# A change to a kernel

A Trainium2 kernel in raw Bass for eight cores. Each change is traced through the code before it is run; then its result is given, and at the end why.

## The inputs

From the reference program:

~~~python
D_MODEL = 2048
BATCH = 4
SEQ = 2048
DEPTH = 1
DEC_BATCH = 128
DEC_SEQ = 4
PAST_LEN = 16384
SSM_WIDTH = D_MODEL // 2
SSM_HEADDIM = 64
SSM_HEADS = SSM_WIDTH // SSM_HEADDIM
SSM_GROUPS = 2
SSM_REP = SSM_HEADS // SSM_GROUPS
D_STATE = 128
CONV_WIDTH = 4
CONV_DIM = SSM_WIDTH + 2 * SSM_GROUPS * D_STATE
SSD_CHUNK = 128
ATT_WIDTH = D_MODEL - SSM_WIDTH
HEAD_DIM = 64
ATT_HEADS = ATT_WIDTH // HEAD_DIM
KV_HEADS = 2
KV_REP = ATT_HEADS // KV_HEADS
WINDOW = 128
ROT_DIM = HEAD_DIM // 4
ROPE_THETA = 500000.0
MIX_WIDTH = SSM_WIDTH + ATT_WIDTH
IN_DIM = SSM_WIDTH + CONV_DIM + SSM_HEADS + ATT_WIDTH + 2 * KV_HEADS * HEAD_DIM
N_MEM = 256
X_HEADS = 4
X_HEAD_DIM = 128
X_WIDTH = X_HEADS * X_HEAD_DIM
D_FF = -(-8 * D_MODEL // (3 * 256)) * 256
EPS = 1e-5
def setup_inputs(seed: int = 0) -> dict:
    key = jax.random.key(seed)
    ks = jax.random.split(key, 30)
    L = DEPTH
    n_buf = min(WINDOW, PAST_LEN)
    def nrm(k, shape, scale):
        return jax.random.normal(k, shape, jnp.float32) * scale
    def gain(k, shape):
        return 1.0 + 0.05 * jax.random.normal(k, shape, jnp.float32)
    dt0 = jnp.exp(jax.random.uniform(ks[13], (L, SSM_HEADS), jnp.float32,
                                     minval=math.log(1e-3), maxval=math.log(1e-1)))
    dt_bias = dt0 + jnp.log(-jnp.expm1(-dt0))
    a_log = jnp.log(jax.random.uniform(ks[14], (L, SSM_HEADS), jnp.float32, minval=1.0, maxval=16.0))
    return {
        'x_prompt': nrm(ks[0], (BATCH, SEQ, D_MODEL), 1.0),
        'x_sample': nrm(ks[1], (DEC_BATCH, DEC_SEQ, D_MODEL), 1.0),
        'mem_prompt': nrm(ks[2], (BATCH, N_MEM, D_MODEL), 1.0),
        'state_ssm': nrm(ks[3], (L, DEC_BATCH, SSM_HEADS, SSM_HEADDIM, D_STATE), 0.5),
        'state_conv': nrm(ks[4], (L, DEC_BATCH, CONV_WIDTH - 1, CONV_DIM), 1.0),
        'cache_swa_k': nrm(ks[5], (L, DEC_BATCH, n_buf, KV_HEADS, HEAD_DIM), 1.0),
        'cache_swa_v': nrm(ks[6], (L, DEC_BATCH, n_buf, KV_HEADS, HEAD_DIM), 1.0),
        'cache_mem_k': nrm(ks[7], (L, DEC_BATCH, N_MEM, X_HEADS, X_HEAD_DIM), 1.0),
        'cache_mem_v': nrm(ks[8], (L, DEC_BATCH, N_MEM, X_HEADS, X_HEAD_DIM), 1.0),
        'norm_mix': gain(ks[9], (L, D_MODEL)),
        'w_in': nrm(ks[10], (L, D_MODEL, IN_DIM), D_MODEL ** -0.5),
        'conv_w': nrm(ks[11], (L, CONV_WIDTH, CONV_DIM), CONV_WIDTH ** -0.5),
        'conv_b': nrm(ks[12], (L, CONV_DIM), 0.02),
        'dt_bias': dt_bias,
        'a_log': a_log,
        'd_skip': gain(ks[15], (L, SSM_HEADS)),
        'gate_norm': gain(ks[16], (L, SSM_WIDTH)),
        'sinks': nrm(ks[17], (L, ATT_HEADS), 0.5),
        'w_out': nrm(ks[18], (L, MIX_WIDTH, D_MODEL), MIX_WIDTH ** -0.5),
        'norm_mem': gain(ks[19], (L, D_MODEL)),
        'norm_x': gain(ks[20], (L, D_MODEL)),
        'w_xq': nrm(ks[21], (L, D_MODEL, X_WIDTH), D_MODEL ** -0.5),
        'w_xk': nrm(ks[22], (L, D_MODEL, X_WIDTH), D_MODEL ** -0.5),
        'w_xv': nrm(ks[23], (L, D_MODEL, X_WIDTH), D_MODEL ** -0.5),
        'w_xo': nrm(ks[24], (L, X_WIDTH, D_MODEL), X_WIDTH ** -0.5),
        'norm_ffn': gain(ks[25], (L, D_MODEL)),
        'w_gate': nrm(ks[26], (L, D_MODEL, D_FF), D_MODEL ** -0.5),
        'w_up': nrm(ks[27], (L, D_MODEL, D_FF), D_MODEL ** -0.5),
        'w_down': nrm(ks[28], (L, D_FF, D_MODEL), D_FF ** -0.5),
        'norm_final': gain(ks[29], (D_MODEL,)),
    }
~~~

## The kernel

This version passes the check below. Parts that the changes do not touch are left out, as marked.

~~~python
import math
import numpy as np
import concourse.bass as bass
import concourse.mybir as mybir
F32 = mybir.dt.float32
BF16 = mybir.dt.bfloat16
AF = mybir.ActivationFunctionType
ALU = mybir.AluOpType
D = 2048
NK = 16
SEQ = 2048
HALF = 1024
# ... lines 13 to 18 left out
COL_Z, COL_XBC, COL_DT, COL_Q, COL_K, COL_V = 0, 1024, 2560, 2576, 3600, 3728
IN_DIM = 3856
C_ID, C_TRI, C_U, C_ONES, C_TRI4, C_U4, C_BLK4, C_OH, C_MC = 0, 128, 256, 384, 512, 576, 640, 704, 720
NCONST = 724
# ... lines 23 to 26 left out
class Marks:
# ... lines 28 to 34 left out
    def sem(self, name):
# ... lines 36 to 39 left out
    def sig(self, name, *idx, by=1):
        s = self.sem(name)
        self.count[name] += by
        self.marks[(name,) + idx] = self.count[name]
        self.latest[name.split('.')[0]] = (s, self.count[name])
        return s, by
    def at(self, name, *idx):
        s = self.sem(name)
        if self.table is None:
            return s, 1
        return s, self.table[(name,) + idx]
    def last(self, engine):
        return self.latest[engine]
    def total(self, name):
        return self.sem(name), self.count[name]
# ... lines 55 to 67 left out
class Place:
# ... lines 69 to 81 left out
    def ring(self, name, k, shape, dtype):
        return [self.put("%s_%d" % (name, i), shape, dtype) for i in range(k)]
# ... lines 84 to 87 left out
ALL = (0, 1, 2, 3, 4, 5, 6, 7)
LO = (0, 1, 2, 3)
HI = (4, 5, 6, 7)
GROUPS = ((0, 512), (512, 512), (HALF, TS))
def build(table):
# ... lines 93 to 95 left out
    at, sig, last = E.at, E.sig, E.last
    pe, act, dve, pool, sp = nc.tensor, nc.scalar, nc.vector, nc.gpsimd, nc.sync
    def din(name, shape):
        return nc.dram_tensor(name, list(shape), F32, kind="ExternalInput").ap()
    def dout(name, shape):
        return nc.dram_tensor(name, list(shape), F32, kind="ExternalOutput").ap()
    xo = din("xo", [HALF, D])
    xpv = din("xpv", [HALF, D])
    xs = din("xs", [TS, D])
    mem = din("mem", [256, D])
    sssm = din("sssm", [NSB, 128, 1024])
    sconv = din("sconv", [128, 12 * 48])
    ck = din("ck", [NSB, 128, 128])
    cv = din("cv", [NSB, 128, 128])
    ckt = din("ckt", [128, NSB, 128])
    cmk = din("cmk", [NSB, 128, 1024])
    cmv = din("cmv", [NSB, 256, 512])
    consts = din("consts", [128, NCONST])
    selbd = din("selbd", [128, 1024])
    pc = din("pc", [128, NPC])
    nrm = din("nrm", [128, 64])
    convw = din("convw", [128, 60])
    hv = din("hv", [4, 16])
# ... lines 119 to 125 stand in the diff
    w_xq = din("w_xq", [128, NK, 512])
    w_xk = din("w_xk", [128, NK, 512])
    w_xv = din("w_xv", [128, NK, 512])
    w_xo = din("w_xo", [128, 4, D])
    w_gate = din("w_gate", [22, 128, NK, 256])
    w_up = din("w_up", [22, 128, NK, 256])
    w_down = din("w_down", [128, 44 * D])
# ... lines 133 to 149 left out
    M = Place(nc, SBUF_LO, SBUF_HI)
    cst = M.put("cst", [128, NCONST], F32)
# ... lines 152 to 154 left out
    hvs = M.put("hvs", [128, 4, 16], F32)
# ... lines 156 to 168 left out
    gn = M.put("gn", [128, 1024], F32)
# ... lines 170 to 180 left out
    identf, tri, Um = cst[:, C_ID:C_ID + 128], cst[:, C_TRI:C_TRI + 128], cst[:, C_U:C_U + 128]
    onesf, one_col = cst[:, C_ONES:C_ONES + 128], cst[:, C_ONES:C_ONES + 1]
    tri4, U4, blk4 = cst[0:TS, C_TRI4:C_TRI4 + 64], cst[0:TS, C_U4:C_U4 + 64], cst[0:TS, C_BLK4:C_BLK4 + 64]
    onehot, maskc = cst[0:TS, C_OH:C_OH + 16], cst[:, C_MC:C_MC + 4]
    dtb, dskip, flag = hvs[:, 0, :], hvs[:, 2, :], pcs[:, 160:161]
    T_AT = SBUF_HI - NK * TALL * 2
    hT = Place(nc, T_AT, SBUF_HI).put("hT", [128, NK, TALL], BF16)
    mixT = Place(nc, T_AT, SBUF_HI).put("mixT", [128, NK, TALL], BF16)
    R0 = M.top
# ... lines 190 to 196 stand in the diff
    xin = A.ring("xin", 2, [128, D], F32)
    xn = A.ring("xn", 2, [128, D], BF16)
    XP_AT = A.top
    xs_p = A.put("xs_p", [128, 8, 1024], BF16)
    XP_END = A.top
    Bt_p = A.put("Bt_p", [128, 8, 256], BF16)
    xw_p = A.put("xw_p", [128, 1024], BF16)
    dt_p = A.put("dt_p", [128, 8, 16], F32)
    dtA_p = A.put("dtA_p", [128, 8, 16], F32)
    kvp = A.put("kvp", [128, 2, 128], F32)
    kbp = A.put("kbp", [128, 128], BF16)
    cbuf = A.ring("cbuf", 2, [128, 3 + 512], F32)
    cacc = A.ring("cacc", 2, [128, 512], F32)
    xcb = A.ring("xcb", 2, [128, 512], BF16)
    och = A.put("och", [128, 12, 3], F32)
    ta = A.put("ta", [128, 128], F32)
# ... lines 213 to 218 stand in the diff
    xs_t = X.put("xs_t", [128, 9, 1024], BF16)
    Bt = X.put("Bt", [128, 9, 256], BF16)
    BT = X.put("BT", [128, 2, TALL], BF16)
    CT = X.put("CT", [128, 2, TALL], BF16)
    Q = Place(nc, XI_AT, XP_AT)
    kvt = Q.ring("kvt", 2, [128, 2, 128], F32)
    kbb = Q.ring("kbb", 2, [128, 128], BF16)
    sct = Q.put("sct", [128, 12, 48], F32)
    sch = Q.put("sch", [128, 12, 48], F32)
    cbs = Q.ring("cbs", 4, [128, 16, 7], F32)
    accs = Q.ring("accs", 4, [128, 16, 4], F32)
    sxc = Q.ring("sxc", 4, [128, TS], BF16)
    wz = [Place(nc, W_AT + 16384 * (1 + i), DK_AT).put("wz_%d" % i, [128, NK, 512], BF16) for i in range(2)]
    wq = [Place(nc, a, a + 16384).put("wq_%d" % i, [128, NK, 512], BF16) for i, a in enumerate((XP_AT, W_AT))]
# ... lines 233 to 235 left out
    Pp = S1.ring("Pp", 2, [128, 4, 128], BF16)
    YA_AT = S1.top
    yA = S1.ring("yA", 2, [128, 1024], F32)
# ... lines 239 to 242 left out
    Po = S1.ring("Po", 2, [128, 4, 128], BF16)
    S2 = Place(nc, XP_END, T_AT)
    xdt = S2.ring("xdt", 2, [128, 1024], BF16)
    xw = S2.put("xw", [128, 1024], BF16)
    hbf = S2.put("hbf", [128, 1024], BF16)
    ov = S2.ring("ov", 2, [128, 4, 65], F32)
    zs = S2.put("zs", [128, 1024], BF16)
    qbf = S2.ring("qbf", 2, [128, 512], BF16)
    qT = S2.ring("qT", 2, [128, 8, 128], BF16)
# ... lines 252 to 287 left out
    xin4 = C1.ring("xin4", 4, [128, 512], F32)
    C2 = Place(nc, W_AT + 32768, R_AT)
    xn1 = C2.ring("xn1", 2, [128, D], BF16)
    SG_AT = C2.top
    sg = C2.ring("sg", 2, [128, 512], F32)
    SG_END = C2.top
    PTs = C2.ring("PTs", 2, [128, 4, 2, 4], BF16)
    h2T, h3T = mixT, mixT
    mkvf = Place(nc, SG_AT, SG_END).ring("mkvf", 2, [128, 512], F32)
    memT = Place(nc, OX_AT, XR_AT).put("memT", [128, NK, 256], BF16)
    xin1 = Place(nc, XR_AT, W_AT).put("xin1", [128, D], F32)
    C3 = Place(nc, XR_AT, W_AT)
    PT = C3.ring("PT", 2, [128, 2, 512], BF16)
    rden = C3.ring("rden", 2, [128, 512], F32)
# ... lines 302 to 308 left out
    wgu = [F.put("w%s_%d" % (nm, i), [128, NK, 256], BF16) for i in range(2) for nm in ("g", "u")]
# ... lines 310 to 312 left out
    wd = G.ring("wd", 2, [128, 10, 256], BF16)
# ... lines 314 to 316 left out
    WB = {
        'dk': (wdk, w_dk), 'x0': (wxb[0], w_xbc[0]), 'x1': (wxb[1], w_xbc[1]), 'x2': (wxb[2], w_xbc[2]),
        'z0': (wz[0], w_z[0]), 'z1': (wz[1], w_z[1]), 'q0': (wq[0], w_q[0]), 'q1': (wq[1], w_q[1]),
        'wo0': (wblk[0], w_out[0]), 'wo1': (wblk[1], w_out[1]), 'wo2': (wblk[2], w_out[2]), 'wo3': (wblk[0], w_out[3]),
        'xk': (wblk[2], w_xk), 'xv': (wblk[0], w_xv), 'xq': (wblk[1], w_xq),
# ... lines 322 to 327 stand in the diff
        return WSEM[name], name
    ORDER = [(g, cc) for cs in (range(4), range(4, 8), range(8, 10)) for g in (0, 1) for cc in cs]
# ... lines 330 to 336 stand in the diff
        if i == 7:
            return kvo[:, 0, :], kvo[:, 1, :]
        if i == 8:
# ... lines 340 to 344 left out
        g, cc = ORDER[n]
# ... lines 346 to 356 left out
    NORM = {
# ... lines 358 to 365 left out
    def xn_of(tag, t):
        return xn[t % 2] if tag == 'in' else xn1[XN.index((tag, t)) % 2]
# ... lines 368 to 370 left out
    FR = (0, 1, 2, 3, 4, 5)
    R6 = (2, 3, 4, 5, 6, 7)
    RD, RS, RV, RL = (0, 1), (2, 3), (4, 5), (6, 7)
    def pe_bank(ring, key, freed):
        b, old = B.take(ring, key, freed)
        if old is not None:
            pe.wait_ge(*at(*old))
        return b
    def pe_acc(out, lhs, rhs, n=NK):
# ... lines 380 to 382 left out
    def ks(ap):
        return [ap[:, k] for k in range(ap.shape[1])]
    def pe_norm(tag, t, ring=ALL):
        rows = NORM[tag][t][0]
        src = xn_of(tag, t)
        pe.wait_ge(*at('act.xn', tag, t))
        for half in range(2):
            b = pe_bank(ring, ('ntr', tag, t, half), ('dve.nT', tag, t, half))
            pt = bankb(b).rearrange("p (k t) -> p k t", k=8)
            for k in range(8):
                kk = half * 8 + k
                i = pe.transpose(pt[:, k, 0:rows], src[0:rows, kk * 128:(kk + 1) * 128], identb[0:rows, 0:rows])
            i.then_inc(*sig('pe.ntr', tag, t, half))
    def pe_dt(tag, src, tiles):
        b = pe_bank(FR, ('dt', tag), ('dve.dt', 'dta', tag))
        for j, i in enumerate(tiles):
            rows = trows(i)
            m = pe_acc(bank(b)[0:rows, j * 16:j * 16 + 16], ks(src[:, :, i * 128:i * 128 + rows]), ks(wdk[:, :, 0:16]))
        m.then_inc(*sig('pe.dt', tag))
    def pe_kv(i):
        src = hTp[:, :, 896:1024] if i == 9 else own(i)
        rows = 128 if i == 9 else trows(i)
        b = pe_bank(FR, ('kv', i), ('act.kv', 'vf', i))
        pe_acc(bank(b)[0:rows, 0:256], ks(src), ks(wdk[:, :, 16:272])).then_inc(*sig('pe.kvp', 'kv', i))
    def pe_ktr(i):
        rows = 128 if i == 9 else trows(i)
# ... lines 409 to 426 stand in the diff
        g, cc = ORDER[n]
        if cc >= 10:
            return
        pe.wait_ge(*at('act.xc', n))
        b = pe_bank(FR, ('xtr', n), ('dve.xst', n))
        src = xc_of(n)
        for t in range(4):
            i = pe.transpose(bankb(b)[:, t * 128:(t + 1) * 128], src[:, t * 128:(t + 1) * 128], identb)
        i.then_inc(*sig('pe.xtr', n))
    def pe_xtrs(cc):
        pe.wait_ge(*at('act.sxc', cc))
        b = pe_bank(FR, ('xtrs', cc), ('dve.xss', cc))
        pe.transpose(bankb(b)[0:TS, 0:128], sxc_of(cc), identb).then_inc(*sig('pe.xtrs', cc))
    def pe_steps(tag, dtA, n, rows, tri_m, ones_m, ring):
        pe.wait_ge(*at('dve.dt', 'dtA', tag))
        b = pe_bank(ring, ('cs', tag), ('act.tot', tag))
# ... lines 443 to 451 left out
            m = pe.matmul(bank(6 + g), lhsT=Bt_p[:, c, g * 128:(g + 1) * 128], rhs=xw_p[:, g * 512:(g + 1) * 512],
                          start=(c == 0), stop=(c == 7))
        m.then_inc(*sig('pe.su', 'p', c))
# ... lines 455 to 480 stand in the diff
                pe_ktr(9)
            if m == 2:
                pe_steps('p', dtA_p.rearrange("p a b -> p (a b)"), 8, 128, tri, onesf, FR)
            if 5 <= m < 13:
                pe_psum_state(m - 5)
            if m > 0 and m % 8 == 7:
                for c4 in range(4):
                    pe_xs(cc - 3 + c4)
# ... lines 489 to 497 left out
            if m == 13:
                pe_steps('o', dtA_o[:, 0:8, :].rearrange("p a b -> p (a b)"), 8, 128, tri, onesf, FR)
            if m == 14:
                pe_steps('s', dtA_o[0:TS, 8, :], 1, TS, tri4, blk4, FR)
        pe_xtrs(8)
        pe_xtrs(9)
    def pe_q(i, h, part):
        rows = trows(i)
# ... lines 506 to 510 left out
        for k in range(8 * part, 8 * part + 8):
            m = pe.matmul(o, lhsT=own(i)[:, k], rhs=wq[h][:, k], start=(k == 0), stop=(k == NK - 1))
# ... lines 513 to 515 left out
        rows = trows(i)
# ... lines 517 to 526 left out
        rows = trows(i)
# ... lines 528 to 708 left out
    def pe_outproj():
        pe.wait_ge(*at('act.mx', 8))
        pe.wait_ge(*at('act.swa', 'am', 8))
        for blk in range(4):
            wb = wslot('wo%d' % blk)
            pe.wait_ge(*at(*wsem('wo%d' % blk)))
            for j, i in enumerate(T3 if blk == 3 else range(9)):
                rows = trows(i)
                b = pe_bank(ALL, ('wo', blk, i), ('dve.x1', blk, i))
                pe_acc(bank(b)[0:rows], ks(mixT[:, :, i * 128:i * 128 + rows]), ks(wb)).then_inc(*sig('pe.wo', blk, i))
# ... lines 719 to 722 left out
    def pe_memkv():
        pe.wait_ge(*at('dve.nT', 'mem', 1, 1))
        pe.wait_ge(*at(*wsem('xk')))
        for h in range(4):
            b = pe_bank(ALL, ('mkT', h), ('act.mem', 'mkT', h))
            pe_acc(bank(b)[:, 0:256], ks(wslot('xk')[:, :, h * 128:(h + 1) * 128]), ks(memT)).then_inc(*sig('pe.mem', 'mkT', h))
        for (nm, isv) in (('xk', 0), ('xv', 1)):
            pe.wait_ge(*at(*wsem(nm)))
            for mt in range(2):
                b = pe_bank(ALL, ('mkv', isv, mt), ('act.mem', 'mkv', isv, mt))
                pe_acc(bank(b), ks(memT[:, :, mt * 128:(mt + 1) * 128]), ks(wslot(nm))).then_inc(*sig('pe.mem', 'mkv', isv, mt))
    def pe_xq():
        wb = wslot('xq')
        pe.wait_ge(*at(*wsem('xq')))
        for gi in (2, 0, 1):
            g0, gsz = GROUPS[gi]
            pe.wait_ge(*at('dve.nT', 'x', (3, 7, 8)[gi], 1))
            for h in range(4):
                b = pe_bank(ALL, ('xq', h, gi), ('act.xq', h, gi))
                pe_acc(bank(b)[:, 0:gsz], ks(wb[:, :, h * 128:(h + 1) * 128]),
                       ks(h2T[:, :, g0:g0 + gsz])).then_inc(*sig('pe.xq', h, gi))
# ... lines 744 to 801 left out
        rows = trows(i)
# ... lines 803 to 821 left out
    def pe_ffn():
        n = 0
        m = 0
        for fb, nf in enumerate(FB):
            for blk in range(nf // 2):
                pe.wait_ge(*at('wg%d' % (n % 2), n))
                pe.wait_ge(*at('wu%d' % (n % 2), n))
                for c2 in range(2):
                    for gi, (g0, gsz) in enumerate(GROUPS):
                        if n == 0 and c2 == 0:
                            if gi == 2:
                                pe_norm('ffn', 8)
                            pe.wait_ge(*at('dve.nT', 'ffn', (3, 7, 8)[gi], 1))
                        b = pe_bank(ALL, ('fg', n, c2, gi), ('act.sg', n, c2, gi))
                        pe_acc(bank(b)[:, 0:gsz], ks(wg[n % 2][:, :, c2 * 128:(c2 + 1) * 128]),
                               ks(h3T[:, :, g0:g0 + gsz])).then_inc(*sig('pe.ffn', 'fg', n, c2, gi))
                        b = pe_bank(ALL, ('fu', n, c2, gi), ('dve.aT', n, c2, gi))
                        pe_acc(bank(b)[:, 0:gsz], ks(wu[n % 2][:, :, c2 * 128:(c2 + 1) * 128]),
                               ks(h3T[:, :, g0:g0 + gsz])).then_inc(*sig('pe.ffn', 'fu', n, c2, gi))
# ... lines 841 to 858 left out
        for q in range(2):
            b = pe_bank(ALL, ('fl', 8, q), ('dve.x4', 8, q))
            for c in range(4):
                mm = pe_acc(bank(b)[:, c * TS:(c + 1) * TS], ks(wdl[:, 2 + 2 * q + c // 2, :, c % 2 * 128:c % 2 * 128 + 128]),
                            ks(aT[:, 0:8, HALF:TALL]), 8)
# ... lines 864 to 889 left out
        pe_ffn()
    def act_norm_a(tag, t):
        rows, src = NORM[tag][t][0:2]
# ... lines 893 to 901 stand in the diff
                       bias=eps_t[0:rows]).then_inc(*sig('act.std', tag, t))
# ... lines 903 to 908 stand in the diff
        t1, t2 = ta[0:rows, 0:n * 16], tb[0:rows, 0:n * 16]
        act.wait_ge(*at('dve.dt', 'dta', tag))
        act.activation(out=t2, in_=t1, func=AF.Abs).then_inc(*sig('act.step'))
# ... lines 912 to 915 left out
    def act_xb(n):
        cc = ORDER[n][1]
        b = bank(B.of[('xb', n)])
        act.wait_ge(*at('pe.xb', n))
# ... lines 920 to 925 left out
        act.activation(out=cacc[n % 2], in_=b, func=AF.Identity, scale=cw[:, cc, 3:4],
                       bias=cw[:, cc, 4:5]).then_inc(*sig('act.tap', n))
    def act_xc(n):
        g, cc = ORDER[n]
# ... lines 930 to 963 left out
        rows = 128 if i == 9 else trows(i)
# ... lines 965 to 969 left out
        act.activation(out=kf[0:rows], in_=b[0:rows, 0:128], func=AF.Copy).then_inc(*sig('act.kv', 'kf', i))
        act.activation(out=vf[0:rows], in_=b[0:rows, 128:256], func=AF.Copy).then_inc(*sig('act.kv', 'vf', i))
    def act_front():
# ... lines 973 to 983 stand in the diff
        act.wait_ge(*at('cst2', 'all'))
        for n in range(NX):
            g, cc = ORDER[n]
# ... lines 987 to 994 left out
            if m >= 8 and m % 8 == 0:
                for c4 in range(4):
                    act_cbs(cc - 4 + c4)
            if m == 10:
                act_dt('o', 128, 8)
            if 11 <= m < 20:
                act_kv(m - 11)
# ... lines 1002 to 1010 stand in the diff
                act_steps_b('p', 8, 128, 0)
            if m >= 8 and m % 8 == 1:
                for c4 in range(4):
                    act_sxc((m // 8 - 1) * 4 + c4)
# ... lines 1015 to 1021 left out
            if n == 4:
                act.activation(out=a_neg, in_=hvs[:, 1, :], func=AF.Exp).then_inc(*sig('act.step', 'aexp'))
                act.activation(out=esink, in_=hvs[:, 3, :], func=AF.Exp).then_inc(*sig('act.step', 'esink'))
            if n - 1 in NA:
                act_norm_b('in', NA[n - 1])
            if n in NA:
                act_norm_a('in', NA[n])
        for c4 in range(8, 12):
            act_cbs(c4)
        act_xc(NX - 1)
        for c4 in range(8, 12):
            act_sxc(c4)
    def act_z(c, h):
        rows = trows(c)
# ... lines 1036 to 1040 left out
    def act_qc(i, h):
        rows = trows(i)
# ... lines 1043 to 1045 left out
        else:
            act.wait_ge(*at('pool.halo', NX - 1))
# ... lines 1048 to 1060 left out
        for nm, dst in (('sp', Pp), ('so', Po)):
# ... lines 1062 to 1140 left out
    def act_sample_swa():
# ... lines 1142 to 1150 left out
        for nm, dst in (('oc', oc_sb), ('dc', dc_sb), ('on', on_sb), ('dn', dn_sb)):
            for g in range(2):
                act.wait_ge(*at('pe.sw', nm, g))
                act.activation(out=dst[:, g * 512:(g + 1) * 512], in_=bank(B.of[(nm, g)])[0:64], func=AF.Copy).then_inc(*sig('act.sw', nm, g))
# ... lines 1155 to 1158 left out
    def act_norm(tag, t):
        n = XN.index((tag, t))
        if tag == 'x':
            act.wait_ge(*at('dve.x1', 3, t))
        elif tag == 'mem':
            act.wait_ge(*at('mem', t))
        else:
            act.wait_ge(*at('dve.x2', t, 3))
        if n >= 2:
            act.wait_ge(*at('pe.ntr', *XN[n - 2], 1))
# ... lines 1169 to 1260 left out
    def dve_rstd(tag, t):
        rows = NORM[tag][t][0] if tag != 'fin' else trows(TF[t])
        s4 = t % 4
        dve.wait_ge(*at('act.std', tag, t))
        dve.reciprocal(out=nst[0:rows, 8 + s4:9 + s4], in_=nst[0:rows, 4 + s4:5 + s4]).then_inc(*sig('dve.rstd', tag, t))
    def dve_nT(tag, t):
        rows, _, wi, dst, c0 = NORM[tag][t]
        for half in range(2):
            dve.wait_ge(*at('pe.ntr', tag, t, half))
            tt(dst[:, half * 8:half * 8 + 8, c0:c0 + rows],
               bankb(B.of[('ntr', tag, t, half)]).rearrange("p (k t) -> p k t", k=8)[:, :, 0:rows],
               bc(nrms[:, wi, half * 8:half * 8 + 8].unsqueeze(2), [128, 8, rows]), ALU.mult, 'dve.nT', tag, t, half)
# ... lines 1273 to 1289 left out
    def dve_kv(i):
        rows = 128 if i == 9 else trows(i)
        kf, vf = kv_dst(i)
        k3 = heads(kf[0:rows], 2)
        x1, x2 = k3[:, :, 0:8], k3[:, :, 8:16]
# ... lines 1295 to 1308 left out
        dve.tensor_copy(out=kbb_of(i)[0:rows], in_=kf[0:rows]).then_inc(*sig('dve.kv', 'kb', i))
# ... lines 1310 to 1312 left out
        rows = 128 if i == 9 else trows(i)
        dve.wait_ge(*at('pe.kvp', 'ktr', i))
        dve.tensor_copy(out=kT[:, kcol(i):kcol(i) + rows], in_=bankb(B.of[('ktr', i)])[:, 0:rows]).then_inc(*sig('dve.kv', 'kT', i))
    def dve_conv(n):
        cc = ORDER[n][1]
        cb, acc = cbuf[n % 2], cacc[n % 2]
        dve.wait_ge(*at('pool.h1', n))
        dve.wait_ge(*at('act.tap', n))
# ... lines 1321 to 1325 left out
    def dve_convs(c0):
        for k in range(4):
            for cc in range(c0, c0 + 4):
                src, acc = cbs[cc % 4], accs[cc % 4]
# ... lines 1330 to 1341 left out
        g, cc = ORDER[n]
# ... lines 1343 to 1369 left out
    def dve_xw(tag, c):
        rows = trows(c)
        src, dst = (xs_p, xw_p) if tag == 'p' else (xs_t, xw)
# ... lines 1373 to 1375 left out
        tt(heads(dst[0:rows], 16), heads(src[0:rows, c, :], 16), bc(wend[0:rows, c, :].unsqueeze(2), [rows, 16, 64]), ALU.mult,
           'dve.xw', tag, c)
    def dve_front():
# ... lines 1379 to 1389 stand in the diff
            if n >= 3:
                dve_xst(n - 3)
            if m == 0:
# ... lines 1393 to 1418 left out
                dve_steps_a('o', 8, 128, 0)
            if m == 16:
                dve_steps_b('o', 8, 128, 0, dt_o[:, 0:8, :])
# ... lines 1422 to 1436 stand in the diff
                dve_xw('p', m - 4)
            if n == 5:
                dve.wait_ge(*at('act.step', 'aexp'))
                dve.tensor_scalar(out=a_neg, in0=a_neg, scalar1=-1.0, scalar2=None, op0=ALU.mult).then_inc(*sig('dve.step'))
                dve.tensor_copy(out=onesb, in_=onesf).then_inc(*sig('dve.step'))
            if n == 6:
                for dst, src in ((bown, tri), (bprev, Um)):
                    dve.tensor_scalar(out=dst, in0=src, scalar1=32768.0, scalar2=-32768.0, op0=ALU.mult,
# ... lines 1445 to 1453 left out
        dve_xst(NX - 3)
# ... lines 1455 to 1457 left out
    def dve_rope_q(i, h):
        rows = trows(i)
        b = bank(B.of[('q', h, i)])[0:rows].rearrange("p (n d) -> p n d", n=8)
        x1, x2 = b[:, :, 0:8], b[:, :, 8:16]
# ... lines 1462 to 1467 left out
        tt(v[0], x1, c, ALU.mult)
        tt(v[1], x2, s, ALU.mult)
# ... lines 1470 to 1475 left out
        rows = trows(i)
# ... lines 1477 to 1507 left out
    def dve_yz(c, rows):
        ya = yA[c % 2][0:rows]
        dve.wait_ge(*at('pool.ssd', 'yA', c))
# ... lines 1511 to 1516 stand in the diff
        for g in range(2):
            sl = slice(g * 512, (g + 1) * 512)
            dve.scalar_tensor_tensor(out=ymix[0:rows, sl], in0=yA[c % 2][0:rows, sl], scalar=g4[0:rows, 4 + g:5 + g],
                                     in1=gn[0:rows, sl], op0=ALU.mult, op1=ALU.mult).then_inc(*sig('dve.ymix', c, g))
# ... lines 1521 to 1617 left out
    def dve_outproj():
        for s in range(NSB - NH, NSB):
            dve.wait_ge(*at('hs%d' % (s % NH), s))
        dve.wait_ge(*at('kvout', 'all'))
# ... lines 1622 to 1659 left out
        rows = trows(i)
# ... lines 1661 to 1708 left out
    def dve_final():
# ... lines 1710 to 1718 left out
        for p in range(10):
# ... lines 1720 to 1730 left out
            if p >= 1:
# ... lines 1732 to 1734 left out
                dve_rstd('fin', p - 1)
# ... lines 1736 to 1747 left out
        dve_final()
    def load_w(name):
        dst = wslot(name)
# ... lines 1751 to 1756 stand in the diff
        pool.tensor_tensor(out=out, in0=in0, in1=in1, op=op).then_inc(*sig(*mark))
    def pool_h1(n):
        g, cc = ORDER[n]
# ... lines 1760 to 1772 left out
        g, cc = ORDER[n]
# ... lines 1774 to 1791 left out
        rows = trows(c)
# ... lines 1793 to 1797 left out
        rows = trows(c)
# ... lines 1799 to 1805 left out
        rows = trows(c)
# ... lines 1807 to 1810 left out
    def pool_ya(c):
        rows = trows(c)
        ya = yA[c % 2][0:rows]
        pool.wait_ge(*at('pool.ssd', 'yB', c))
        pool.wait_ge(*at('dve.yd', c, 1))
# ... lines 1816 to 1823 stand in the diff
            cc = ORDER[n][1]
            pool_h1(n)
            if m > 0 and m % 8 == 7:
                for c4 in range(4):
                    pool_cbs(cc - 3 + c4)
            pool_h2(n)
            if m > 0 and m % 8 == 7:
                for c4 in range(4):
                    pool_sch(cc - 3 + c4)
            if n == 4:
                load_w('dk')
                load_w('x2')
            if m == 8:
                pool.wait_ge(*at('pe.xs', 3))
                load_w('q1')
            if m == 13:
                pool.wait_ge(*at('pe.su', 'p', 7))
                load_w('q0')
            if m == 16:
                pool.wait_ge(*at('pe.xs', 7))
                load_w('z0')
        pool.wait_ge(*at('pe.xs', 11))
        load_w('z1')
# ... lines 1847 to 1866 left out
    def load_cm(s):
        pool.dma_start(out=mkb[s % 4], in_=cmk[s].rearrange("d (h m) -> d h m", h=4)).then_inc(*sig('mk%d' % (s % 4), s, by=16))
        pool.dma_start(out=mvb[s % 4], in_=cmv[s].rearrange("(mt m) c -> m mt c", m=128)).then_inc(*sig('mv%d' % (s % 4), s, by=16))
    def load_gu(n):
        for k0 in range(0, NK, 4):
            pool.dma_start(out=wg[n % 2][:, k0:k0 + 4], in_=w_gate[n, :, k0:k0 + 4]).then_inc(*sig('wg%d' % (n % 2), n, by=16))
        for k0 in range(0, NK, 4):
            pool.dma_start(out=wu[n % 2][:, k0:k0 + 4], in_=w_up[n, :, k0:k0 + 4]).then_inc(*sig('wu%d' % (n % 2), n, by=16))
    def pool_program():
# ... lines 1876 to 1879 left out
        pool.dma_start(out=kcT, in_=ckt).then_inc(*sig('kct', by=16))
        pool.dma_start(out=vc_b, in_=cv.rearrange("b j c -> j b c")).then_inc(*sig('vcb', by=16))
# ... lines 1882 to 1900 left out
        for cb in range(4):
            pool.dma_start(out=wbo[:, :, cb * 512:(cb + 1) * 512], in_=w_xo[:, :, cb * 512:(cb + 1) * 512]).then_inc(*sig('wxo', by=16))
# ... lines 1903 to 1917 left out
        for nf in FB:
# ... lines 1919 to 1924 left out
            for cb in range(8 if f0 < 36 else 2):
# ... lines 1926 to 1928 left out
                for fq in range(0, nf, 5):
                    fe = min(nf, fq + 5)
                    pool.dma_start(out=wd[m % 2][:, fq:fe, :], in_=w_down[:, d0 + fq * 256:d0 + fe * 256].rearrange("p (f n) -> p f n", n=256)).then_inc(*sig('wd%d' % (m % 2), m, by=16))
# ... lines 1932 to 1934 left out
        for cb in range(2, 8):
            d0 = 36 * D + cb * 8 * 256
            pool.dma_start(out=wdl[:, cb - 2], in_=w_down[:, d0:d0 + 2048].rearrange("p (f n) -> p f n", n=256)).then_inc(*sig('wl%d' % min(cb - 2, 2), cb, by=16))
    def sp_program():
        def load_x(t):
            rows = NORM['in'][t][0]
            src = xpv[t * 128:(t + 1) * 128, :] if t < 8 else (xo[(t - 8) * 128:(t - 7) * 128, :] if t < 16 else xs)
            if t >= 6:
                sp.wait_ge(*at('act.xn', 'in', t - 6 if t < 8 else t - 2))
            sp.dma_start(out=xin[xslot(t)][0:rows], in_=src).then_inc(*sig('x%d' % xslot(t), t, by=16))
        sp.dma_start(out=cst, in_=consts).then_inc(*sig('cst', by=16))
# ... lines 1946 to 1951 stand in the diff
        sp.wait_ge(*at('pool.sch', 11))
        sp.dma_start(out=s_conv.rearrange("p (a b) -> p a b", a=12), in_=sch).then_inc(*sig('scv', by=16))
        sp.wait_ge(*at('pool.halo', NX - 1))
        sp.dma_start(out=o_conv.rearrange("p (a b) -> p a b", a=12), in_=och).then_inc(*sig('ocv', by=16))
        sp.wait_ge(*at('dve.kv', 'krope', 8))
        sp.wait_ge(*at('act.kv', 'vf', 8))
        sp.dma_start(out=o_k, in_=kvo[:, 0, :]).then_inc(*sig('kvout', by=16))
        sp.dma_start(out=o_v, in_=kvo[:, 1, :]).then_inc(*sig('kvout', by=16))
        for l in range(4):
            sp.dma_start(out=s_k[:, 124 + l, :], in_=kvo[l:TS:4, 2, :]).then_inc(*sig('kvout', by=16))
            sp.dma_start(out=s_v[:, 124 + l, :], in_=kvo[l:TS:4, 3, :]).then_inc(*sig('kvout', *(('all',) if l == 3 else ()), by=16))
        sp.dma_start(out=s_k[:, 0:124, :], in_=ck[:, 4:128, :]).then_inc(*sig('kvold', by=16))
        sp.dma_start(out=s_v[:, 0:124, :], in_=cv[:, 4:128, :]).then_inc(*sig('kvold', by=16))
        sp.wait_ge(*at('pe.q', 0, 8))
        sp.dma_start(out=selb, in_=selbd.rearrange("p (b t) -> p b t", b=16)).then_inc(*sig('selb', by=16))
        sp.wait_ge(*at('pe.z', 1, 8))
        for s in range(NH):
            sp.dma_start(out=h0f[s], in_=sssm[s]).then_inc(*sig('h0f%d' % s, s, by=16))
        sp.wait_ge(*at('dve.st', 'o', 7, 1))
        sp.dma_start(out=o_ssm, in_=state).then_inc(*sig('ossm', by=16))
        for s in range(NSB):
            sp.wait_ge(*at('dve.sm', 'hn', s, 1))
            sp.dma_start(out=s_ssm[s], in_=h0f[s % NH]).then_inc(*sig('hs%d' % (s % NH), s, by=16))
            if 1 <= s <= NSB - NH:
                sp.wait_ge(*at('hs%d' % ((s - 1) % NH), s - 1))
                sp.dma_start(out=h0f[(s - 1) % NH], in_=sssm[s - 1 + NH]).then_inc(*sig('h0f%d' % ((s - 1) % NH), s - 1 + NH, by=16))
# ... lines 1978 to 1980 left out
        for n, (blk, i) in enumerate(tiles):
            rows = trows(i)
            if n >= 4:
                sp.wait_ge(*at('dve.x1', *tiles[n - 4]))
            src = xo[i * 128:(i + 1) * 128, blk * 512:(blk + 1) * 512] if i < 8 else xs[:, blk * 512:(blk + 1) * 512]
            sp.dma_start(out=xin4[n % 4][0:rows], in_=src).then_inc(*sig('x%d' % (2 + n % 4), 'r', n, by=16))
        for t in T3[5:]:
            sp.wait_ge(*at('dve.x1', 3, t))
        for mt in range(2):
            if mt == 1:
                sp.wait_ge(*at('act.xn', 'mem', 0))
            sp.dma_start(out=xin1, in_=mem[mt * 128:(mt + 1) * 128, :]).then_inc(*sig('mem', mt, by=16))
        for isv in range(2):
            for mt in range(2):
                sp.wait_ge(*at('act.mem', 'mkv', isv, mt))
                sp.dma_start(out=(o_mv if isv else o_mk)[mt * 128:(mt + 1) * 128, :], in_=mkvf[mt]).then_inc(*sig('mko%d' % mt, 2 * isv + mt, by=16))
        sp.wait_ge(*at('pe.ffn', 'fu', 21, 1, 2))
        sp.dma_start(out=nfb, in_=nfin.partition_broadcast(128)).then_inc(*sig('nfb', by=16))
        for p, t in enumerate(TF):
            rows = trows(t)
            sp.wait_ge(*at('dve.yt', p))
            sp.dma_start(out=y[t * 128:(t + 1) * 128, :] if t < 8 else ys, in_=resid[0:rows, t, :]).then_inc(*sig('yo', t, by=16))
# ... lines 2003 to 2032 left out
def make_selb():
    selb = (np.arange(64)[None, :] // 4 == np.arange(16)[:, None])
    return np.ascontiguousarray(np.broadcast_to(selb.reshape(1, 1024), (128, 1024)).astype(np.float32))
# ... lines 2036 to 2049 left out
def block_weights(inp):
    def kb(w, n):
        k, m = w.shape
        return np.ascontiguousarray(w.reshape(k // 128, 128, m // n, n).transpose(2, 1, 0, 3))
    def g(name):
        return np.asarray(inp[name][0], dtype=np.float32)
    w = g('w_in')
    cols = [COL_Q + a + o + i for a in (0, 256) for o in (0, 512) for i in range(256)]
    dk = np.concatenate([w[:, COL_DT:COL_DT + 16], w[:, COL_K:COL_K + 256]], 1)
    wd = g('w_down').reshape(44, 128, 8, 256)
    parts, f0 = [], 0
# ... lines 2061 to 2067 stand in the diff
def make_in_maps(inp, cores=range(8)):
    f = lambda a: np.ascontiguousarray(np.asarray(a, dtype=np.float32))
    consts = make_consts()
    nrm = np.stack([f(inp['norm_mix'][0]), f(inp['norm_x'][0]), f(inp['norm_ffn'][0]), f(inp['norm_mem'][0])], 0)
    nrm = np.ascontiguousarray(nrm.reshape(4, 16, 128).transpose(2, 0, 1).reshape(128, 64))
    cwv = np.concatenate([f(inp['conv_w'][0]), f(inp['conv_b'][0])[None]], 0)
    cwv = np.ascontiguousarray(cwv.reshape(5, 12, 128).transpose(2, 1, 0).reshape(128, 60))
    hv = np.stack([f(inp['dt_bias'][0]), f(inp['a_log'][0]), f(inp['d_skip'][0]), f(inp['sinks'][0])], 0)
    shared = dict(consts=consts, selbd=make_selb(), nrm=nrm, convw=cwv, hv=f(hv), gnorm=f(inp['gate_norm'][0]), nfin=f(inp['norm_final']),
                  **block_weights(inp))
    xp = inp['x_prompt']; maps = []
    for c in cores:
        b, h = c // 2, c % 2
        m = dict(shared)
# ... lines 2082 to 2084 left out
        m['xs'] = f(np.asarray(inp['x_sample'])[sb].reshape(TS, D))
        m['mem'] = f(inp['mem_prompt'][b])
        m['sssm'] = f(np.asarray(inp['state_ssm'])[0, sb].reshape(NSB, 1024, 128).transpose(0, 2, 1))
        m['sconv'] = f(np.asarray(inp['state_conv'])[0, sb].reshape(48, 12, 128).transpose(2, 1, 0).reshape(128, 576))
        m['ck'] = f(np.asarray(inp['cache_swa_k'])[0, sb].reshape(NSB, 128, 128))
        m['ckt'] = f(m['ck'].transpose(2, 0, 1))
        m['cv'] = f(np.asarray(inp['cache_swa_v'])[0, sb].reshape(NSB, 128, 128))
        m['cmk'] = f(np.asarray(inp['cache_mem_k'])[0, sb].reshape(NSB, 256, 4, 128).transpose(0, 3, 2, 1).reshape(NSB, 128, 1024))
        m['cmv'] = f(np.asarray(inp['cache_mem_v'])[0, sb].reshape(NSB, 256, 512))
# ... lines 2094 to 2127 left out
~~~

## The check

Each version is built for the chip and then run in the instruction-level simulator with its race detector on. The run must end, and the outputs must be finite and agree with the reference within bounds. A version can fail by a data race, a semaphore race, a deadlock, NaN or inf, wrong values, a read of memory that it has not written, or a refusal by the build. The simulator fills memory that was never written with NaN and refuses most reads of bytes that still belong to an earlier tile.

## Change 1, to the kernel above

~~~diff
--- before.py
+++ after.py
@@ -119,7 +119,7 @@
     gnorm = din("gnorm", [1024])
     nfin = din("nfin", [D])
     w_dk = din("w_dk", [128, NK, 272])
-    w_xbc = din("w_xbc", [3, 128, NK, 512])
+    w_xbc = din("w_xbc", [3, 128, 4, NK, 128])
     w_z = din("w_z", [2, 128, NK, 512])
     w_q = din("w_q", [2, 128, NK, 512])
     w_out = din("w_out", [4, 128, NK, 512])
@@ -190,7 +190,7 @@
     A = Place(nc, R0, T_AT)
     hTp = A.put("hTp", [128, NK, HALF], BF16)
     W_AT = A.top
-    wxb = A.ring("wxb", 3, [128, NK, 512], BF16)
+    wxb = A.ring("wxb", 3, [128, 4, NK, 128], BF16)
     DK_AT = A.top
     wdk = A.put("wdk", [128, NK, 272], BF16)
     XI_AT = A.top
@@ -213,6 +213,7 @@
     tb = A.put("tb", [128, 128], F32)
     kvs = A.put("kvs", [128, 64], F32)
     xin += Place(nc, T_AT, SBUF_HI).ring("xine", 4, [128, D], F32)
+    sqx = xs_p[:, 4:6, :].rearrange("p t c -> p (t c)")
     def xslot(t):
         return t if t < 6 else t % 2
     X = Place(nc, R0, W_AT)
@@ -322,6 +323,7 @@
     }
     WSEM = {'dk': 'wa', 'x0': 'wb', 'x1': 'wc', 'x2': 'wd', 'q0': 'wa', 'q1': 'wb', 'z0': 'wc', 'z1': 'wd',
             'wo0': 'we', 'wo1': 'wf', 'wo2': 'wg', 'wo3': 'we', 'xk': 'wg', 'xv': 'we', 'xq': 'wf'}
+    XSEM = ('wg0', 'wg1', 'wu0', 'wu1')
     def wslot(name):
         return WB[name][0]
     def wsem(name):
@@ -330,7 +332,8 @@
     NP = len(ORDER)
     ORDER += [(g, cc) for b in range(3) for g in (2, 3) for cc in range(4 * b, 4 * b + 4)]
     NX = len(ORDER)
-    NA = {3: 8, 5: 9, 7: 10, 10: 11, 12: 12, 14: 13, 16: 14, 19: 15, 22: 16}
+    NA = {5: 8, 7: 9, 9: 10, 11: 11, 13: 12, 15: 13, 17: 14, 19: 15, 22: 16}
+    XT = {4: (), 5: (0,), 6: (1, 2), 7: (3, 4), 8: (5, 6)}
     def kv_dst(i):
         if i == 9:
             return kvp[:, 0, :], kvp[:, 1, :]
@@ -409,18 +412,18 @@
         pe.wait_ge(*at('dve.kv', 'kb', i))
         b = pe_bank(FR, ('ktr', i), ('dve.kv', 'kT', i))
         pe.transpose(bankb(b)[:, 0:rows], kbb_of(i)[0:rows], identb[0:rows, 0:rows]).then_inc(*sig('pe.kvp', 'ktr', i))
-    def pe_xb(n):
+    def pe_xb(n, ring=FR):
         g, cc = ORDER[n]
-        wcol = ks(wxb[cc // 4][:, :, (cc % 4) * 128:(cc % 4 + 1) * 128])
+        wcol = ks(wxb[cc // 4][:, cc % 4])
         src = hTp[:, :, g * 512:(g + 1) * 512] if g < 2 else hT[:, :, (g - 2) * 512:(g - 1) * 512]
-        b = pe_bank(FR, ('xb', n), ('act.tap', n))
+        b = pe_bank(ring, ('xb', n), ('act.tap', n))
         pe_acc(bank(b), wcol, ks(src)).then_inc(*sig('pe.xb', n))
     def pe_ch(cc):
-        wcol = ks(wxb[2][:, :, (cc % 4) * 128:(cc % 4 + 1) * 128])
+        wcol = ks(wxb[2][:, cc % 4])
         b = pe_bank(FR, ('ch', cc), ('act.ch', cc))
         pe_acc(bank(b)[:, 0:16], wcol, ks(hTp[:, :, HALF - 16:HALF])).then_inc(*sig('pe.ch', cc))
     def pe_xs(cc):
-        wcol = ks(wxb[cc // 4][:, :, (cc % 4) * 128:(cc % 4 + 1) * 128])
+        wcol = ks(wxb[cc // 4][:, cc % 4])
         b = pe_bank(FR, ('xs', cc), ('act.cbs', cc))
         pe_acc(bank(b)[:, 0:TS], wcol, ks(hT[:, :, HALF:TALL])).then_inc(*sig('pe.xs', cc))
     def pe_xtr(n):
@@ -455,26 +458,30 @@
     def pe_front():
         pe.wait_ge(*at('dve.one', 'const'))
         for t in range(4):
-            pe_norm('in', t, FR)
-        for n in range(NX):
+            pe_norm('in', t, LO)
+        for n in range(4):
+            pe.wait_ge(*at(XSEM[n], 'x0', n))
+            if n == 0:
+                pe.wait_ge(*at('dve.nT', 'in', 3, 1))
+            pe_xb(n, (4 + n,))
+            if n >= 1:
+                pe_norm('in', 3 + n, LO)
+        pe_norm('in', 7, LO)
+        for n in range(4, NX):
             g, cc = ORDER[n]
             m = n - NP
-            if n == 4:
-                pe_norm('in', 7, FR)
             if m == 0:
                 pe_ch(10)
                 pe_ch(11)
                 pe.wait_ge(*at(*wsem('dk')))
                 pe_dt('p', hTp, range(8))
                 pe_kv(9)
-            if n in (0, 8, 16):
+            if n in (8, 16):
                 pe.wait_ge(*at(*wsem('x%d' % (n // 8))))
             pe.wait_ge(*at('dve.nT', 'in', 4 * g + 3, 1))
             pe_xb(n)
-            if n >= 2:
-                pe_xtr(n - 2)
-            if 1 <= n < 4:
-                pe_norm('in', 3 + n, FR)
+            for k in XT.get(n, (n - 2,)):
+                pe_xtr(k)
             if n - 2 in NA:
                 pe_norm('in', NA[n - 2], FR)
             if m == 1:
@@ -893,9 +900,9 @@
         s4 = t % 4
         if tag == 'in':
             act.wait_ge(*at('x%d' % xslot(t), t))
-            if t >= 2:
+            if t >= 8:
                 act.wait_ge(*at('pe.ntr', tag, t - 2, 1))
-        act.activation(out=xn_of(tag, t)[0:rows], in_=src[0:rows], func=AF.Square,
+        act.activation(out=sqx if tag == 'in' and t < 8 else xn_of(tag, t)[0:rows], in_=src[0:rows], func=AF.Square,
                        accum_out=nst[0:rows, s4:s4 + 1]).then_inc(*sig('act.step'))
         act.wait_ge(*last('act'))
         act.activation(out=nst[0:rows, 4 + s4:5 + s4], in_=nst[0:rows, s4:s4 + 1], func=AF.Sqrt, scale=1.0 / D,
@@ -903,6 +910,8 @@
     def act_norm_b(tag, t):
         rows, src = NORM[tag][t][0:2]
         act.wait_ge(*at('dve.rstd', tag, t))
+        if tag == 'in' and 2 <= t < 8:
+            act.wait_ge(*at('pe.ntr', tag, t - 2, 1))
         act.activation(out=xn_of(tag, t)[0:rows], in_=src[0:rows], func=AF.Copy,
                        scale=nst[0:rows, 8 + t % 4:9 + t % 4]).then_inc(*sig('act.xn', tag, t))
     def act_dt(tag, rows, n):
@@ -973,11 +982,10 @@
         act.dma_start(out=pcs, in_=pc).then_inc(*sig('cst2', by=16))
         act.dma_start(out=cw, in_=convw.rearrange("p (a b) -> p a b", a=12)).then_inc(*sig('cst2', by=16))
         for i in range(4):
-            act.dma_start(out=hvs[:, i, :], in_=hv[i].partition_broadcast(128)).then_inc(*sig('cst2', by=16))
-        act.dma_start(out=gn, in_=gnorm.partition_broadcast(128)).then_inc(*sig('cst2', 'all', by=16))
+            act.dma_start(out=hvs[:, i, :], in_=hv[i].partition_broadcast(128)).then_inc(*sig('cst2', *(('all',) if i == 3 else ()), by=16))
         act.wait_ge(*at('dve.one', 'const'))
-        for t in range(5):
-            if t < 4:
+        for t in range(9):
+            if t < 8:
                 act_norm_a('in', t)
             if t >= 1:
                 act_norm_b('in', t - 1)
@@ -1002,9 +1010,6 @@
             if m == 14:
                 act_steps_a('o', 8, 128, 0)
             act_xb(n)
-            if n < 4:
-                act_norm_a('in', 4 + n)
-                act_norm_b('in', 4 + n)
             if n >= 1:
                 act_xc(n - 1)
             if m == 4:
@@ -1379,11 +1384,11 @@
         dve.wait_ge(*at('cst', 'all'))
         dve.tensor_copy(out=identb, in_=identf).then_inc(*sig('dve.step'))
         dve.memset(eps_t, EPS).then_inc(*sig('dve.one', 'const'))
-        for t in range(4):
+        for t in range(8):
             dve_rstd('in', t)
             if t >= 1:
                 dve_nT('in', t - 1)
-        dve_nT('in', 3)
+        dve_nT('in', 7)
         dve.wait_ge(*at('cst2', 'all'))
         for n in range(NX):
             m = n - NP
@@ -1422,15 +1427,9 @@
                 dve_steps_a('s', 1, TS, 8)
             if m == 17:
                 dve_steps_b('s', 1, TS, 8, dt_o[0:TS, 8:9, :])
-            if 2 <= n < 5:
-                dve_nT('in', 2 + n)
-            if n == 4:
-                dve_nT('in', 7)
             if n - 3 in NA:
                 dve_nT('in', NA[n - 3])
             dve_conv(n)
-            if n < 4:
-                dve_rstd('in', 4 + n)
             if n in NA:
                 dve_rstd('in', NA[n])
             if 5 <= m < 12:
@@ -1511,6 +1510,8 @@
         dve.wait_ge(*at('act.z', 1, c))
         tt(ya, ya, zs[0:rows], ALU.mult, 'dve.yz', c)
     def dve_ymix(c, rows):
+        if c == 0:
+            dve.wait_ge(*at('cst', 'gn'))
         dve.wait_ge(*at('act.gstd', c))
         dve.reciprocal(out=g4[0:rows, 4:6], in_=g4[0:rows, 2:4]).then_inc(*sig('dve.step'))
         vchain()
@@ -1751,6 +1752,10 @@
         sem = wsem(name)
         src = WB[name][1]
         n = src.shape[2]
+        if name in ('x1', 'x2'):
+            for c4 in range(4):
+                pool.dma_start(out=dst[:, c4], in_=src[:, c4]).then_inc(*sig(*sem, by=16))
+            return
         for k0 in range(0, NK, 4):
             pool.dma_start(out=dst[:, k0:k0 + 4, 0:n], in_=src[:, k0:k0 + 4]).then_inc(*sig(*sem, by=16))
     def ptt(out, in0, in1, op, *mark):
@@ -1816,8 +1821,12 @@
         ptt(ya, ya, yB[0:rows], ALU.add, 'pool.ssd', 'yA', c)
     def pool_front():
         pool.memset(v_tok[:, :, :, 64:65], 1.0).then_inc(*sig('pool.vones'))
-        load_w('x0')
-        pool.wait_ge(*at('act.xn', 'in', 3))
+        for c4 in range(4):
+            if c4 >= 1:
+                t = (1, 3, 4)[c4 - 1]
+                pool.wait_ge(*at('x%d' % t, t))
+            pool.dma_start(out=wxb[0][:, c4], in_=w_xbc[0, :, c4]).then_inc(*sig(XSEM[c4], 'x0', c4, by=16))
+        pool.wait_ge(*at('act.xn', 'in', 6))
         load_w('x1')
         for n in range(NX):
             m = n - NP
@@ -1946,6 +1955,8 @@
         sp.dma_start(out=nrms, in_=nrm.rearrange("p (a b) -> p a b", a=4)).then_inc(*sig('cst', 'all', by=16))
         for t in range(17):
             load_x(t)
+            if t == 10:
+                sp.dma_start(out=gn, in_=gnorm.partition_broadcast(128)).then_inc(*sig('cst', 'gn', by=16))
         sp.wait_ge(*at('act.xn', 'in', 16))
         sp.wait_ge(*at('pe.ntr', 'in', 16, 1))
         sp.dma_start(out=sct, in_=sconv.rearrange("p (a b) -> p a b", a=12)).then_inc(*sig('sct', by=16))
@@ -2061,7 +2072,7 @@
     for nf in (10, 10, 8, 8, 8):
         parts.append(wd[f0:f0 + nf].transpose(1, 2, 0, 3).reshape(128, -1))
         f0 += nf
-    return dict(w_dk=kb(dk, 272)[0], w_xbc=kb(w[:, COL_XBC:COL_XBC + 1536], 512), w_z=kb(w[:, COL_Z:COL_Z + 1024], 512),
+    return dict(w_dk=kb(dk, 272)[0], w_xbc=np.ascontiguousarray(kb(w[:, COL_XBC:COL_XBC + 1536], 128).reshape(3, 4, 128, NK, 128).transpose(0, 2, 1, 3, 4)), w_z=kb(w[:, COL_Z:COL_Z + 1024], 512),
                 w_q=kb(w[:, cols], 512), w_out=kb(g('w_out'), 512), w_xq=kb(g('w_xq'), 512)[0], w_xk=kb(g('w_xk'), 512)[0],
                 w_xv=kb(g('w_xv'), 512)[0], w_xo=kb(g('w_xo'), D)[0], w_gate=kb(g('w_gate'), 256), w_up=kb(g('w_up'), 256),
                 w_down=np.ascontiguousarray(np.concatenate(parts, 1)))
~~~

### Trace

1. The diff in order.
 - `w_xbc` becomes [3, 128, 4, NK, 128], and each `wxb` slot becomes [128, 4, NK, 128] BF16.
 - `sqx` is a new view of `xs_p[:, 4:6, :]`.
 - `XSEM` reuses `wg0, wg1, wu0, wu1`. `NA` moves; `XT` is new.
 - `pe_xb` gains `ring`. `pe_xb`, `pe_ch` and `pe_xs` slice `wxb` by column block.
 - `pe_front`: norms 0..7 use banks 0-3, and xb 0..3 use banks 4..7.
 - `act_norm_a/b`: Square goes to `sqx` for t < 8, and the `pe.ntr` wait moves to b for 2 <= t < 8.
 - ACT and DVE preambles cover eight tiles; the per-n norm blocks for n < 4 go.
 - `gn` moves from ACT/`cst2` to SP/`cst`, with a wait in `dve_ymix`.
 - Pool: x0 in four DMAs paced by x1, x3, x4; x1/x2 by column block. The host packing follows.

2. Weight layout. `kb(w, 128)` gives [12, 128, 16, 128]; the reshape to (3, 4, 128, 16, 128) and transpose (0, 2, 1, 3, 4) give [3, 128, 4, 16, 128]. Element [b, p, c4, k, j] is row 128k+p, column 128(4b+c4)+j, which is block cc = 4b+c4. `ks(wxb[cc // 4][:, cc % 4])` has shape [128, 16, 128] and yields sixteen [128, 128] operands. A slot is 4·16·128·2 = 16384 bytes as before, so `wz` at `W_AT + 16384 * (1 + i)` still fits below `DK_AT`. DMA source and destination are both [128, 16, 128]. The cast from F32 to BF16 runs on the Pool queue, where the Trainium skill's DMA page puts casts. This closes.

3. Weight semaphores. For x0 each chunk has its own semaphore: +16, mark `(XSEM[c4], 'x0', c4)` = 16, and PE waits for it before xb(c4). All four have been waited for before n = 4 reuses slot 0. Later `load_gu(0)` adds 4·16 to `wg0`, mark 80, and PE waits for 80 in program order after 16. Could the FFN loads meet the early wait? The early loads had to complete for PE to reach xb(3), and `pool_front` itself waits for `pe.xs` 3 and more before it ends, so the FFN increments come after. x1 and x2 still issue four DMAs, mark 64. `wb` now counts only from q1; the table records the same count. Closed.

4. Pool's pacing waits. `pool.wait_ge(*at('x1', 1))` needs 16. Tile 7 also increments `x1`, but `load_x(7)` waits for `act.xn` 1, itself after ACT's wait for `x1` >= 16. So the two DMAs are never in flight together and 16 means tile 1 alone. `x3` and `x4` next increment in the `xin4` phase, far later. SP needs nothing from Pool for tiles 0..5, so no cycle arises. Then `act.xn` 6 needs `pe.ntr` 4, after xb(1), hence chunks 0 and 1, both issued earlier. Closed.

5. `sqx`. The operand is [128, 2048] BF16 against `src` [128, 2048]; contiguous, legal for ScalarE in SBUF. Square(t+1) comes after Sqrt(t), which waited for Square(t) by `last('act')`, so write after write is ordered. Does DVE overwrite tiles 4..5 with transposed data in time order? `dve_rstd('in', 7)` waits for `act.std` 7, which follows Square 7, and every `dve_xst` is later on DVE. Nobody reads the scratch. Closed.

6. `xn` and `nst`. For t = 2, b(2) waits for `pe.ntr` 0 half 1 before writing `xn[0]`; for t = 7, `pe.ntr` 5. For t = 8, Square writes `xn[0]` after `pe.ntr` 6. Slots of `nst` recur every four tiles: a(4) comes after b(2), and b(0) waited for rstd 0, so column 4 is free. DVE's rstd(4) rewrites column 8; before it DVE did nT(2), which waited for `pe.ntr` 2, behind `act.xn` 2, so b(0)'s read is over. Closed.

7. Preamble deadlock. ACT runs a0, a1, b0, a2, b1, ..., a7, b6, b7. DVE runs rstd0, rstd1, nT0, rstd2, nT1, ..., rstd7, nT6, nT7. rstd(t) needs a(t); b(t-1) needs rstd(t-1), already issued; a(6) needs x6, which needs `act.xn` 0. PE: norms 0..3 take banks 0,1 / 2,3 / 0,1 / 2,3, norm 2 waiting for nT0. xb(0) needs chunk 0 and nT3; norm 4 follows xb(1). nT4 waits for norm 4; xb(1) needs no conv, because banks 4..7 have not been used. `act.xn` 7 needs `pe.ntr` 5, after xb(2) with chunk 2. No cycle.

8. The delayed transposes. The bank chooser is left out; a round robin per ring gives: xb4 0, xb5 1, xtr0 2, xb6 3, xtr1 4, xtr2 5, xb7 0, xtr3 1, xtr4 2, norm 8 on 3 and 4, xb8 5, xtr5 0, xtr6 1. The wait inside `act_xc` is left out; two `xcb` slots suggest xc(n) waits for xtr(n-2).
 - ACT iteration 3: xc(2) needs xtr0, at PE n = 5 after xb5; its bank 2 needs nT7, done.
 - Iteration 4: xc(3) needs xtr1, bank 4 freed by tap 0. Iteration 5: xc(4) needs xtr2, which needs xc(2) and tap 1.
 - Iteration 6: xc(5) needs xtr3, behind xb7 (tap 4) and tap 5, both issued.
 - Iteration 7: xc(6) needs xtr4, with bank 2 freed by xst 0.
 - PE n = 8: xb8 needs xst 2, DVE n = 5; xtr6 needs xc(6), ACT 7, and xst 3, DVE n = 6, all reachable.
 - n = 9 on: one transpose per trip, n-2. `XT` covers 0..6 once each, and the last two chunks have cc >= 10.
 Oldest-first would place xb4 on bank 4 (tap 0), equally reachable. Closed.

9. Moved `NA`. a(8) at ACT 5, rstd(8) at DVE 5, b(8) at ACT 6, norm 8 at PE 7, nT 8 at DVE 8. Tile 11: key 11, nT at DVE 14, needed at PE n = 20. Tile 15: key 19, nT at 22, needed at 24. nT 8 overwrites `xine`, whose readers b(2)..b(5) precede `act.xn` 8. Closed.

10. Banks 6 and 7. xb(2) and xb(3) leave data there until taps 2 and 3. `pe_psum_state(0)` writes them at m = 5, n = 25. PE by then waited for `act.xc` 2 and 3 inside xtr2 and xtr3, later on ACT than the taps. No collision and no lost accumulation; the group begins with `start=(c == 0)`.

11. `gn`. SP issues it after `load_x(10)`, which waited for `act.xn` 8, behind DVE's wait for `cst` 'all'. So that early wait cannot be met by the `gn` increments. F32 to F32 on SP needs no cast. `dve_ymix` waits at c == 0; the caller's chunk order is left out, and ascending c makes that the first read. `cst2` 'all' now sits on hv 3, the last of six DMAs. Closed on the printed lines.

12. Weighing. No fault was found. The riskiest new accesses are xb(2) and xb(3) in the state banks 6 and 7, closed by `pe.wait_ge(*at('act.xc', n))` in `pe_xtr`; then the postponed transposes, closed by step 8. What is left open is the unseen bank chooser and the chunk order at `dve_ymix`. The forecast is that the version passes.

Verdict before the run: it passes the check (chance of passing: 85 in 100).

### Result

The version passed the check. It also gave the right result on a Trainium2 chip.

## Why change 1 passed

A near version deadlocked:

~~~text
DeadlockException: Deadlock detected!
simulate(): machine quiescent with 5 timeline(s) still parked — deadlock:
  Core 0: PE waits for ACT, ACT waits for PE.
  Core 0: PE is stuck at I-472 (EventSemaphore, just before kernel.py:397): act.xn (Sem101) is 8 and must be >= 9. ACT I-14864 (Activation, kernel.py:915) would add 1, but comes 5 instructions after I-14859, where ACT is stuck; 28 more instructions would add to it.
  Core 0: ACT is stuck at I-14859 (EventSemaphore, just before kernel.py:942): pe.xtr (Sem110) is 1 and must be >= 2. PE I-514 (Matmult, kernel.py:437) would add 1, but comes 42 instructions after I-472, where PE is stuck; 38 more instructions would add to it.
[cut]
~~~

From that version to this one:

~~~diff
--- before.py
+++ after.py
@@ -333,5 +333,5 @@
     ORDER += [(g, cc) for b in range(3) for g in (2, 3) for cc in range(4 * b, 4 * b + 4)]
     NX = len(ORDER)
-    NA = {3: 8, 5: 9, 7: 10, 10: 11, 12: 12, 14: 13, 16: 14, 19: 15, 22: 16}
+    NA = {5: 8, 7: 9, 9: 10, 11: 11, 13: 12, 15: 13, 17: 14, 19: 15, 22: 16}
     XT = {4: (), 5: (0,), 6: (1, 2), 7: (3, 4), 8: (5, 6)}
     def kv_dst(i):
~~~

The place most likely to break is the first late norm, tile 8, among the postponed transposes. On ACT, trip n runs `act_xc(n - 1)` before `act_norm_b('in', NA[n - 1])`. On PE, `pe_norm('in', NA[n - 2], FR)` comes after the transposes of `XT.get(n, (n - 2,))`. If xc(k) waits for xtr(k-2), as the two `xcb` slots suggest and the message bears out for k = 3, key k therefore needs xtr(k-2) issued on PE before that norm.

With key 5, norm 8 stands in PE trip 7, after xtr 3 and 4. xc(5) waits for xtr 3, so ACT reaches b(8) in trip 6 and `act.xn` becomes 9.

The near version has `3: 8`. PE trip 5 issues only xtr 0 and then norm 8, while b(8) stands in ACT trip 4 behind xc(3), which waits for xtr 1, issued in PE trip 6. The message fits: PE stops with `act.xn` at 8 and needs 9, ACT stops with `pe.xtr` at 1 and needs 2, and the PE increment comes 42 instructions after I-472. The wait inside `act_xc` is not printed, but the counts name its parts: the ninth `act.xn` is tile 8's, the second `pe.xtr` is xtr 1's, and ACT stops five instructions before the scaling in b(8), which fits xc(3) in the same trip.

The two versions differ only in `NA`, so `5: 8` prevents this cycle.

The trace in hindsight. Step 8 decided it, by placing xtr 3 and 4 before norm 8 on PE; step 9 gave b(8) at ACT 6 and norm 8 at PE 7. Neither step said that norm 8 waits for b(8), which follows xc(5) on ACT, so the closest cycle was avoided without being named. Step 8's "two `xcb` slots suggest xc(n) waits for xtr(n-2)" rested on left-out lines; the near message, with ACT needing a second transpose, supports it. Its bank order was a guess, and step 11 assumed ascending chunks at `dve_ymix`. The pass shows that neither place fails, but does not show which bank order is used.

To carry over. When transposes are postponed on PE and a norm is placed by a separate table, check for each early key that the transpose which ACT awaits before that norm's scaling is issued on PE before the norm itself.
